# A change to a kernel

A Trainium2 kernel in Tile. Each change is traced through the code before it is run; then its result is given, and at the end why.

## The inputs

From the reference program:

~~~python
D_MODEL = 1024
BATCH = 1
SEQ = 2048
DEPTH = 1
DEC_BATCH = 8
DEC_SEQ = 4
PAST_LEN = 8192
PAGE_SIZE = 128
HEAD_DIM = 64
N_ATT_HEADS = 8
ATT_WIDTH = N_ATT_HEADS * HEAD_DIM
ATT_SCALE = HEAD_DIM ** -0.5
DILATED_GROUPS = ((128, 1), (512, 4), (2048, 16))
WINDOW_MAX = 2048
BAND_BLOCK = 128
ROPE_THETA = 10000.0
N_RET_HEADS = 4
RET_QK_DIM = 64
RET_V_DIM = 128
RET_QK_WIDTH = N_RET_HEADS * RET_QK_DIM
RET_V_WIDTH = N_RET_HEADS * RET_V_DIM
RET_CHUNK = 128
MIX_WIDTH = RET_V_WIDTH + ATT_WIDTH
IN_WIDTHS = (RET_QK_WIDTH, RET_QK_WIDTH, RET_V_WIDTH, RET_V_WIDTH, ATT_WIDTH, ATT_WIDTH, ATT_WIDTH)
IN_WIDTH = 2 * RET_QK_WIDTH + 2 * RET_V_WIDTH + 3 * ATT_WIDTH
D_FF = -(-8 * D_MODEL // (3 * 256)) * 256
N_MOD = 6
EPS = 1e-6
kernel_name = 'hymba_retention_dilated_attn_step'
_drawn_inputs = setup_inputs
def setup_inputs(seed: int = 0) -> dict:
    key = jax.random.key(seed)
    ks = jax.random.split(key, 18)
    buf = min(WINDOW_MAX, PAST_LEN)
    def nrm(k, shape, scale):
        return jax.random.normal(k, shape, jnp.float32) * scale
    return {
        'x_prompt': nrm(ks[0], (BATCH, SEQ, D_MODEL), 1.0),
        'x_sample': nrm(ks[1], (DEC_BATCH, DEC_SEQ, D_MODEL), 1.0),
        'cache_attn_k': nrm(ks[2], (DEPTH, DEC_BATCH, buf, N_ATT_HEADS, HEAD_DIM), 1.0),
        'cache_attn_v': nrm(ks[3], (DEPTH, DEC_BATCH, buf, N_ATT_HEADS, HEAD_DIM), 1.0),
        'state_ret': nrm(ks[4], (DEPTH, DEC_BATCH, N_RET_HEADS, RET_QK_DIM, RET_V_DIM), 1.0),
        'c_prompt': nrm(ks[5], (BATCH, D_MODEL), 1.0),
        'c_sample': nrm(ks[6], (DEC_BATCH, D_MODEL), 1.0),
        'w_ada': nrm(ks[7], (DEPTH, D_MODEL, N_MOD * D_MODEL), 0.5 * D_MODEL ** -0.5),
        'b_ada': nrm(ks[8], (DEPTH, N_MOD * D_MODEL), 0.02),
        'norm1_g': 1.0 + nrm(ks[9], (DEPTH, D_MODEL), 0.02),
        'w_in': nrm(ks[10], (DEPTH, D_MODEL, IN_WIDTH), D_MODEL ** -0.5),
        'w_out': nrm(ks[11], (DEPTH, MIX_WIDTH, D_MODEL), MIX_WIDTH ** -0.5),
        'norm2_g': 1.0 + nrm(ks[12], (DEPTH, D_MODEL), 0.02),
        'w_gate': nrm(ks[13], (DEPTH, D_MODEL, D_FF), D_MODEL ** -0.5),
        'w_up': nrm(ks[14], (DEPTH, D_MODEL, D_FF), D_MODEL ** -0.5),
        'w_down': nrm(ks[15], (DEPTH, D_FF, D_MODEL), D_FF ** -0.5),
        'final_g': 1.0 + nrm(ks[16], (D_MODEL,), 0.02),
    }
def setup_inputs(seed=0):
    import zlib
    import numpy as np
    out = dict(_drawn_inputs(seed))
    spreads = {}
    factors = {'cache_attn_k': 2.982, 'norm2_g': 8.0, 'final_g': 2.853}
    for name, (base, spread) in spreads.items():
        noise = np.random.default_rng([zlib.crc32(name.encode()), seed]).standard_normal(out[name].shape)
        drawn = base * np.exp(spread * noise) if base else spread * noise
        out[name] = jnp.asarray(drawn.astype(out[name].dtype))
    for name, factor in factors.items():
        out[name] = (out[name] * factor).astype(out[name].dtype)
    return out
~~~

## The kernel

This version passes the check below. Parts that the changes do not touch are left out, as marked.

~~~python
from contextlib import ExitStack
import concourse.bass as bass
import concourse.tile as tile
from concourse import mybir
from concourse._compat import with_exitstack
F32 = mybir.dt.float32
F32R = mybir.dt.float32r
AF = mybir.ActivationFunctionType
ALU = mybir.AluOpType
PSUM = bass.MemoryType.PSUM
DRAM = bass.MemoryType.DRAM
T, DM, NS, NB, NT4 = 2048, 1024, 32, 8, 4
HD, NAH, NRH, RV = 64, 8, 4, 128
DFF, NFF = 2816, 22
EPS = 1e-6
NEG = -1.0e30
HT = 1024
# ... lines 18 to 81 left out
def hybrid_step(ctx: ExitStack, tc: tile.TileContext, i: dict, o: dict):
    nc = tc.nc
    pe, act, dve, pool, sp = nc.tensor, nc.scalar, nc.vector, nc.gpsimd, nc.sync
    def f32(ap):
        return ap.bitcast(F32)
# ... lines 87 to 101 left out
    def phase():
        s = ExitStack()
        def pools(name, bufs, space=None):
            uid[0] += 1
            kw = {"reuse_waits": "tile"} if space is None else {"space": space, "reuse_waits": "tile"}
# ... lines 107 to 162 left out
    def phase_in():
        st, P = phase()
        with st:
# ... lines 166 to 204 left out
            pieces = [(j, p) for j in range(len(jobs)) for p in range(8)]
# ... lines 206 to 212 left out
                    t = wraw.tile([128, 512], F32, tag="raw", name="raw")
                    dma(t, i["w_in"][0, p * 128:(p + 1) * 128, n * 512:(n + 1) * 512])
                    raws[j, p] = t
            def split_next(eng=None):
                if nsplit[0] < len(pieces):
# ... lines 218 to 221 left out
                    hi, lo = whls[j]
# ... lines 223 to 243 left out
            def norm1a(t):
                x = xts.pop(t)
                xn = xnp.tile([128, DM], F32, tag="xn", name="xn")
                s3 = sm.tile([128, 3], F32, tag="s3", name="s3")
                act.activation(xn, x, AF.Square, accum_out=s3[:, 0:1])
                rstd_of(s3[:, 2:3], s3[:, 0:1], DM, s3[:, 1:2])
                dve.tensor_scalar(xn, x, s3[:, 2:3], None, ALU.mult)
                xns[t] = xn
            def norm1b(t):
                xn = xns.pop(t)
                h = tp.tile([128, 8, 128], F32, tag="h", name="h")
                for g in range(2):
# ... lines 256 to 258 left out
                    for k in range(4):
                        kk = 4 * g + k
                        dve.tensor_scalar(h[:, kk], pt[:, k * 128:(k + 1) * 128], modA[0][:, kk, 0:1], modB[0][:, kk, 0:1],
                                          ALU.mult, ALU.add)
# ... lines 263 to 265 left out
                pool.tensor_tensor(hl, h, f32(hh), ALU.subtract)
                hTs[t] = (hh, hl)
            def norm_sample(x, hilo_hi, hilo_lo, which, ppool):
                s3 = sm.tile([128, 3], F32, tag="s3", name="s3")
                xsn = xnp.tile([128, DM], F32, tag="xn", name="xsn")[0:NS]
                act.activation(xsn, x, AF.Square, accum_out=s3[0:NS, 0:1])
                rstd_of(s3[0:NS, 2:3], s3[0:NS, 0:1], DM, s3[0:NS, 1:2])
                dve.tensor_scalar(xsn, x, s3[0:NS, 2:3], None, ALU.mult)
                pt = ppool.tile([128, 512], F32, tag="T", name="xsT")
                v = pt[:, 0:256].rearrange("p (k b t) -> p k b t", k=8, t=4)
                for k in range(8):
                    pe.transpose(pt[:, k * 32:(k + 1) * 32], xsn[:, k * 128:(k + 1) * 128], ident[0:NS, 0:NS])
                t = tp.tile([128, 8, 128], F32, tag="h", name="hs")
                tv = t[:, 0:2, :].rearrange("p a (b t) -> p (a b) t", t=4).rearrange("p (k b) t -> p k b t", k=8)
                for b in range(NB):
                    a_ = modA[which][:, :, 1 + b:2 + b].to_broadcast([128, 8, 4])
                    b_ = modB[which][:, :, 1 + b:2 + b].to_broadcast([128, 8, 4])
                    dve.tensor_tensor(tv[:, :, b], v[:, :, b], a_, ALU.mult)
                    dve.tensor_tensor(tv[:, :, b], tv[:, :, b], b_, ALU.add)
                tf = t[:, 0:2, :].rearrange("p a n -> p (a n)").rearrange("p (k n) -> p k n", k=8)
                act.copy(hilo_hi, tf)
                dve.tensor_tensor(hilo_lo, tf, f32(hilo_hi), ALU.subtract)
            def qk_out(t, which, z):
                hi = zhp.tile([128, 512], F32R, tag="zhi", name="zhi")
                lo = zhp.tile([128, 512], F32R, tag="zlo", name="zlo")
                act.copy(hi, z)
                pool.tensor_tensor(lo, z, f32(hi), ALU.subtract)
                return t, which, hi, lo
            def qk_T(t, which, hi, lo):
                for a, s in enumerate((hi, lo)):
# ... lines 296 to 301 left out
            def gemm(t, c, j):
                hi, lo = whls[j]
                hh, hl = hTs[t]
                ps = psz.tile([128, 512], F32, tag="z", name="z")
                for k in range(8):
                    pe.matmul(ps, hh[:, k, :], hi[:, k, :], start=(k == 0), stop=False)
                    pe.matmul(ps, hh[:, k, :], lo[:, k, :], start=False, stop=False)
                for k in range(8):
                    pe.matmul(ps, hl[:, k, :], hi[:, k, :], start=False, stop=(k == 7))
                return ps
            def evac(t, c, ps):
                r0 = t * 128
                if c in (0, 3, 4):
                    tab = tabs.pop((t, c))
# ... lines 316 to 319 left out
                elif c == 1:
# ... lines 321 to 323 left out
                elif c == 2:
# ... lines 325 to 327 left out
                elif c in (3, 4):
# ... lines 329 to 333 left out
                else:
# ... lines 335 to 340 left out
                    pool.tensor_tensor(v[:, :, 0:64], zv, f32(v[:, :, 64:128]), ALU.subtract)
# ... lines 342 to 348 left out
            def sample_chunk(c, j):
                hi, lo = whls[j]
                ps = psz.tile([128, 512], F32, tag="z", name="zsps")
                for w_i, w in enumerate((hi, lo)):
# ... lines 353 to 355 left out
                s = zp.tile([128, 512], F32, tag="z", name="zs")[0:NS]
                act.copy(s, ps[32:64, :])
                dve.tensor_tensor(s, ps[0:32, :], s, ALU.add)
                if c in (0, 3, 4):
                    rotate(s, s, rots[:, 1 if c else 0].rearrange("p (o a) v d -> p o a v d", o=1), max(0, c - 2), rp, NS, "s")
                elif c == 2:
# ... lines 362 to 372 left out
            for a in range(2):
                vst.append(one.tile([128, NAH, 128], F32R, name=f"vst{a}"))
# ... lines 375 to 395 left out
            for j, (hf, c) in enumerate(jobs):
                for s in range(8):
                    t = hf * 8 + s
                    load_next()
                    tn, cn = (t + 1, c) if s < 7 else (hf * 8, c + 1) if c < 5 else (8, 0)
                    if cn in (0, 3, 4) and not (hf == 1 and c == 5 and s == 7):
                        load_tab(tn, cn)
                    if hf == 0 and c == 0:
# ... lines 404 to 411 left out
                    if len(pend) > 1 or pend and c == 5:
                        qk_T(*pend.pop(0))
                    e = evac(t, c, ps)
                    if e:
                        pend.append(e)
                    if hf == 0 and (c == 4 and s >= 5 or c == 5 and s < 5):
                        load_x(s + 3 if c == 4 else 11 + s)
                    if hf == 0 and c == 4 and s == 7:
                        norm1a(8)
                    if hf == 0 and c == 5:
# ... lines 422 to 425 left out
                if hf == 0:
                    if c == 0:
                        xs = xp.tile([128, DM], F32, tag="x", name="xs")[0:NS]
# ... lines 429 to 431 left out
                whls.pop(j)
            while pend:
                qk_T(*pend.pop(0))
            settle()
    def attention():
        st, P = phase()
        with st:
# ... lines 439 to 459 left out
            def load_qk(h):
# ... lines 461 to 465 left out
                r = slice(h * 64, h * 64 + 64)
# ... lines 467 to 485 left out
            for b in range(4):
                for j in range(2):
                    groups.append([unit(4, b, 2 * j + e) for e in range(2)])
                for j in range(2):
                    groups.append([unit(1, 4 * b + 2 * j + e) for e in range(2)])
            NG = len(groups)
            def row_max(h, gi):
# ... lines 493 to 496 left out
                for step, t0, prev, _, _, mc in groups[gi]:
# ... lines 498 to 501 left out
                    kc = slice(k0, k0 + (n - 1) * step + 1, step)
                    qc = slice(t0, t0 + 127 * step + 1, step)
                    pe.matmul(s, d["qh"][:, qc], d["ks"][:, kc], start=True, stop=False)
                    pe.matmul(s, d["ql"][0:64, qc], d["k2"][0:64, kc], start=False, stop=True)
                    todo.append((s, n, mc, off))
                junk = jk.tile([128, 512], F32, tag="j", name="junk")
                for s, n, mc, off in todo:
                    dve.tensor_tensor_reduce(out=junk[:, off - n:off], in0=s, in1=mask[:, 256 - n:256], scale=1.0, scalar=-3.0e38,
                                             op0=ALU.add, op1=ALU.max, accum_out=d["m"][:, mc:mc + 1])
# ... lines 511 to 525 left out
            def stats2(h):
# ... lines 527 to 531 left out
                dve.tensor_scalar(n[:, 0], r[:, 0], -1.0, None, ALU.mult)
                dve.scalar_tensor_tensor(n[:, 1], r[:, 0], -1.0, f32(n[:, 0]), ALU.mult, ALU.subtract)
# ... lines 534 to 538 left out
            def weights(h, gi):
# ... lines 540 to 542 left out
                ns = [256 if u[3] else 128 for u in groups[gi]]
                mk = maskr[:, 1 if groups[gi][0][0] == 1 else 0]
                if len(set(ns)) == 1:
                    m_ = mk[:, 0:ns[0]].rearrange("p (o n) -> p o n", o=1).to_broadcast([128, len(ns), ns[0]])
                    pe.matmul(ps[:, 0:sum(ns)].rearrange("p (o n) -> p o n", o=len(ns)), identr, m_, start=True, stop=False)
                else:
                    pe.matmul(ps[:, 0:384], identr, mk, start=True, stop=False)
                for x, (step, t0, _, nxt, kt, _) in enumerate(groups[gi]):
                    n = ns[x]
                    s = ps[:, off:off + n]
                    off += n
                    kc = slice(t0, t0 + 127 * step + 1, step)
# ... lines 555 to 561 left out
                    pe.matmul(s, d["k2"][0:66, kc], q2, start=False, stop=(x == len(ns) - 1))
                p = pp.tile([128, 512], F32, tag="p", name="p")
                hi = ptp.tile([128, 512], F32R, tag="ph", name="ph")
                lo = ptp.tile([128, 512], F32R, tag="pl", name="pl")
                act.activation(p[:, 0:off], ps[:, 0:off], AF.Exp)
                act.copy(hi[:, 0:off], p[:, 0:off])
                (dve if gi in DV else pool).tensor_tensor(lo[:, 0:off], p[:, 0:off], f32(hi[:, 0:off]), ALU.subtract)
                return h, gi, hi, lo
            ACC = {}
            def values(h, gi, hi, lo):
# ... lines 572 to 579 left out
                for j, (step, t0, _, nxt, kt, _) in enumerate(groups[gi]):
                    n = 256 if nxt else 128
                    for e in range(n // 128):
                        q0 = t0 + 128 * step * e
                        cs = slice(off + 128 * e, off + 128 * e + 128)
                        if step == 16:
                            todo.append(("d", slice(128 * j, 128 * j + 128), step, kt, cs))
                        else:
                            todo.append((q0 // 512, q0 % 512 // (128 if step == 1 else 1), step, kt, cs))
                    off += n
                for x, (b, oc, step, kt, cs) in enumerate(todo):
# ... lines 591 to 600 left out
                    elif step == 4:
# ... lines 602 to 604 left out
                    ph, pl = hi[:, cs], lo[:, cs]
# ... lines 606 to 610 left out
                if gi < 4:
                    ov = d["y"].rearrange("p (u r) -> p r u", r=16)[:, 4 * gi:4 * gi + 4]
                    act.copy(ov, ACC.pop("d")[0:66].rearrange("p (r u) -> p r u", r=4))
                elif (gi - 4) % 4 == 3:
                    s = slice(512 * bank, 512 * bank + 512)
                    y = d["y"][:, s].rearrange("p (i r) -> p r i", r=4)
                    dve.tensor_tensor(y, ACC.pop(bank)[0:66].rearrange("p (r i) -> p r i", r=4), y, ALU.add)
# ... lines 618 to 635 left out
            def finish1(h, bank):
                s = slice(512 * bank, 512 * bank + 512)
# ... lines 638 to 640 left out
                dve.tensor_tensor(rb, H[h]["y"][0:64, s], rb, ALU.mult)
            def finish2(h, bank):
                s = slice(512 * bank, 512 * bank + 512)
                rb = H[h].pop(("rb", bank))
                hi = fin.tile([64, 512], F32R, tag="yh", name="yh")
                lo = fin.tile([64, 512], F32R, tag="yl", name="yl")
                act.copy(hi, rb)
                dve.tensor_tensor(lo, rb, f32(hi), ALU.subtract)
                r0 = 512 + h * 64
                for a, t in enumerate((hi, lo)):
                    later(d_mix[a][r0:r0 + 64, s], t)
                if bank == 3:
                    H.pop(h)
# ... lines 654 to 662 left out
            for a in range(3):
                dve.tensor_scalar(k2s[a][64:66], zero[64:66, 0:1].to_broadcast([2, T]), 1.0, None, ALU.add)
            for t in [v16] + v1s + v4s:
                pool.tensor_scalar(t[:, :, 128:130], zero[:, 0:32].rearrange("p (b d) -> p b d", d=2), 1.0, None, ALU.add)
# ... lines 667 to 675 left out
            for n in range(A0, NAH * NG + LAG + 18):
                tick()
                h, s = divmod(n, NG)
                if 0 <= h < NAH:
                    q.append(weights(h, s))
# ... lines 681 to 690 left out
                for f in due.pop(n, []):
                    f()
                if q and (len(q) > LAG or h == NAH):
                    a = q.pop(0)
                    f = values(*a)
                    if f and f[1] == 3:
                        for x, g in ((1, den1), (3, den1r), (5, den2), (6, den2w), (8, den2r)):
                            due.setdefault(n + x, []).append(lambda h=a[0], g=g: g(h))
                        for b in range(4):
                            due.setdefault(n + 10 + b, []).append(lambda h=a[0], b=b: finish1(h, b))
                            due.setdefault(n + 11 + b, []).append(lambda h=a[0], b=b: finish2(h, b))
# ... lines 702 to 708 left out
    def mixing():
        st, P = phase()
        with st:
# ... lines 712 to 739 left out
            def rk(c):
                d = S[c]
                kz = d["kz"] = wk.tile([128, 256], F32, tag="kz", name="kz")
                pool.tensor_tensor(kz.rearrange("p (h d) -> p h d", d=64), d["z"][:, 256:512].rearrange("p (h d) -> p h d", d=64),
                                   xz.rearrange("p (h o) -> p h o", o=1).to_broadcast([128, 4, 64]), ALU.mult)
            def r1(c):
# ... lines 746 to 752 left out
                for e in range(2):
                    es = slice(64 * e, 64 * e + 64)
                    act.copy(qpad[c % 2][es, e::2], v[es])
                    if c:
                        dve.tensor_tensor(qxpad[c % 2][es, e::2], v[es], xit[es, e::2], ALU.mult)
                act.copy(kT, pt[:, 256:512].rearrange("p (k n) -> p k n", k=2))
            def r2(c):
# ... lines 760 to 764 left out
                dve.tensor_tensor(ss, sc, intra, ALU.mult)
            def r3(c):
# ... lines 767 to 779 left out
                for h in range(4):
                    act.activation(y[:, h], op[:, h], AF.Square, accum_out=st4[:, 0, h:h + 1])
                pool.tensor_scalar(st4[:, 1], st4[:, 0], 1.0 / RV, EPS, ALU.mult, ALU.add)
                pool.tensor_tensor(st4[:, 2], st4[:, 1], nhalf, ALU.pow)
                for h in range(4):
# ... lines 785 to 787 left out
                    if c:
                        dve.scalar_tensor_tensor(r, r, _gpow(h, 128), u, ALU.mult, ALU.add)
                    else:
                        dve.tensor_copy(r, u)
                for h in range(4):
                    dve.scalar_tensor_tensor(y[:, h], op[:, h], st4[:, 2, h:h + 1], z[:, 1024 + h * 128:1152 + h * 128],
                                             ALU.mult, ALU.mult)
            def r4(c):
                d = S.pop(c)
# ... lines 797 to 800 left out
                hi = wk.tile([128, 4, 128], F32R, tag="yh", name="yh")
                lo = wk.tile([128, 4, 128], F32R, tag="yl", name="yl")
                act.copy(hi, v)
                dve.tensor_tensor(lo, v, f32(hi), ALU.subtract)
                for a, s in enumerate((hi, lo)):
# ... lines 806 to 809 left out
            def ada_load():
                if apieces:
                    n, q = apieces.pop(0)
                    t = arp.tile([128, 2, 512], F32, tag="r", name="ar")
                    dma(t, i["w_ada"][0, q * 256:(q + 1) * 256, n * 512:(n + 1) * 512].rearrange("(k p) n -> p k n", p=128))
                    if q == 0:
                        b = A[n] = amod.tile([9, 512], F32, tag="b", name="ab")
                        dma(b, i["b_ada"][:, n * 512:(n + 1) * 512].to_broadcast([9, 512]))
                    araw.append((n, q, t))
            def ada_split():
                if araw:
                    n, q, t = araw.pop(0)
# ... lines 822 to 828 stand in the diff
                    return
                n, q, hi, lo = A["q"].pop(0)
                if q == 0:
                    A["ps"] = pD.tile([128, 512], F32, tag="d", name="adaps")
                ps = A["ps"]
                for k in range(2):
                    pe.matmul(ps[0:42, :], cs2[:, 2 * q + k, :], hi[:, k], start=(q == 0 and k == 0), stop=False)
                    pe.matmul(ps[0:42, :], cs2[:, 2 * q + k, :], lo[:, k], start=False, stop=(q == 3 and k == 1))
                if q == 3:
                    m = amod.tile([9, 512], F32, tag="m", name="am")
                    act.copy(m, ps[32:41, :])
                    dve.tensor_tensor(m, ps[0:9, :], m, ALU.add)
                    dve.tensor_tensor(m, m, A.pop(n), ALU.add)
# ... lines 842 to 845 left out
            def ada_T():
                if "T" not in A:
                    return
                n, m = A.pop("T")
# ... lines 850 to 869 left out
            zs = one.tile([NS, 2560], F32, name="zs")
            def sa1():
# ... lines 872 to 877 left out
                dve.tensor_tensor(kn[1], kv_, f32(kn[0]), ALU.subtract)
                for k in range(4):
                    for e in range(2):
                        ps = slice(64 * e, 64 * e + 64)
                        src = pt[ps, k * 32:k * 32 + 32].rearrange("p (b t) -> p b t", t=4)
                        act.copy(qb[0][ps, k, :, 2 * k + e, :], src)
                        dve.tensor_tensor(qb[1][ps, k, :, 2 * k + e, :], src, f32(qb[0][ps, k, :, 2 * k + e, :]), ALU.subtract)
            def sr1():
                pool.tensor_tensor(qx.rearrange("p (h d) -> p h d", d=64), zs[:, 0:256].rearrange("p (h d) -> p h d", d=64),
                                   sx[:, 0].rearrange("p (h o) -> p h o", o=1).to_broadcast([32, 4, 64]), ALU.mult)
            def sr2():
# ... lines 889 to 894 left out
                for a in range(2):
                    for e in range(2):
                        es = slice(64 * e, 64 * e + 64)
                        act.copy(qz[es, a, e::2], pt[es, 128 * a:128 * a + 64].rearrange("p (k n) -> p k n", k=2))
            def sr3():
# ... lines 900 to 902 left out
                dve.tensor_tensor(scs, ps[0:32, 0:128].rearrange("p (h n) -> p h n", h=4), sintra, ALU.mult)
# ... lines 904 to 912 left out
            def sr5():
# ... lines 914 to 916 left out
                for h in range(4):
                    act.activation(ys[:, h * 128:(h + 1) * 128], pt[0:32, h * 128:(h + 1) * 128], AF.Square,
                                   accum_out=st4s[:, 0, h:h + 1])
                pool.tensor_scalar(st4s[:, 1], st4s[:, 0], 1.0 / RV, EPS, ALU.mult, ALU.add)
                pool.tensor_tensor(st4s[:, 2], st4s[:, 1], nhalf[0:32], ALU.pow)
                for h in range(4):
                    s = slice(h * 128, (h + 1) * 128)
                    dve.scalar_tensor_tensor(ys[:, s], pt[0:32, s], st4s[:, 2, h:h + 1], zs[:, 1024 + h * 128:1152 + h * 128],
                                             ALU.mult, ALU.mult)
            def sr6():
# ... lines 927 to 931 left out
                dve.tensor_tensor(mixs[:, 0:4, 32:64], v, f32(mixs[:, 0:4, 0:32]), ALU.subtract)
            KZ = {}
            def sk(b):
                k = KZ[b] = swk.tile([32, 4, 64], F32, tag="kzb", name="kzb")
                pool.tensor_tensor(k, zs[:, 256:512].rearrange("p (h d) -> p h d", d=64),
                                   sx[:, 1 + b].rearrange("p (h o) -> p h o", o=1).to_broadcast([32, 4, 64]), ALU.mult)
            def su(b):
                k = KZ.pop(b)
# ... lines 940 to 943 left out
                for h in range(4):
                    pr, off = h // 2, 64 * (h % 2)
                    r = st0[off:off + 64, b, pr, :]
                    dve.scalar_tensor_tensor(r, r, _gpow(h, 4), pu[off:off + 64, pr * 256 + 2 * off:pr * 256 + 2 * off + 128], ALU.mult,
                                             ALU.add)
# ... lines 949 to 951 left out
            raw, KT, VH, B = {}, {}, {}, {}
            def load_kv(which, x):
# ... lines 954 to 956 left out
                t = raw[which, x] = kvp.tile([128, 512], F32, tag=which, name=f"s{which}")
# ... lines 958 to 962 left out
                if which == "v" and n == 0:
                    vn = raw["n", b] = vnp.tile([4, 512], F32, tag="vn", name="vn")
                    dma(vn, d_zs[4 * b:4 * b + 4, 2560:3072])
            def k_T(x):
                k = raw.pop(("k", x))
# ... lines 968 to 974 left out
                dve.tensor_tensor(kl, v, f32(kh), ALU.subtract)
                KT[x] = (kh, kl)
            def scores(x):
                b, n = divmod(x, 7)
                kh, kl = KT.pop(x)
# ... lines 980 to 982 left out
                    B[b]["ps"] = pS.tile([128, 512], F32, tag="s", name="sps")
                d = B[b]
                ps = d["ps"]
                parts = [(kh, kl, slice(0, 128), slice(128 * (n % 4), 128 * (n % 4) + 128))]
                if n == 6:
                    parts.append((kn[0], kn[1], slice(4 * b, 4 * b + 4), slice(384, 388)))
# ... lines 989 to 994 left out
                if n in (3, 6):
                    hf = n // 4
                    w = 388 if hf else 512
                    dve.tensor_tensor_reduce(out=d["S"][:, 512 * hf:512 * hf + w], in0=ps[0:32, 0:w],
                                             in1=smask[:, 512 * hf:512 * hf + w], scale=1.0, scalar=-3.0e38, op0=ALU.add,
                                             op1=ALU.max, accum_out=d["m"][:, hf:hf + 1])
                if n == 6:
                    m, S_ = d["m"], d["S"]
                    dve.tensor_tensor(m[:, 0:1], m[:, 0:1], m[:, 1:2], ALU.max)
                    dve.tensor_scalar(m[:, 0:1], m[:, 0:1], -1.0, None, ALU.mult)
                    act.activation(S_, S_, AF.Exp, bias=m[:, 0:1], accum_out=m[:, 2:3])
                    dve.reciprocal(m[:, 3:4], m[:, 2:3])
            def weights_T(b):
# ... lines 1008 to 1016 left out
                dve.tensor_tensor(PT[:, 0:7, 32:64], pv, f32(PT[:, 0:7, 0:32]), ALU.subtract)
                dve.tensor_tensor(PT[0:4, 7, 32:64], pt[0:4, 224:256], f32(PT[0:4, 7, 0:32]), ALU.subtract)
            def v_split(x):
                b, n = divmod(x, 7)
                v = raw.pop(("v", x))
# ... lines 1022 to 1024 left out
                pool.tensor_tensor(vl, v, f32(vh), ALU.subtract)
                VH[x] = (vh, vl)
                if n == 0:
                    vn = raw.pop(("n", b))
# ... lines 1029 to 1031 left out
                    pool.tensor_tensor(vnl, vn, f32(vnh), ALU.subtract)
                    VH["n", b] = (vnh, vnl)
            def values(x):
# ... lines 1035 to 1039 left out
                for a, v in enumerate(VH.pop(x)):
                    pe.matmul(po[0:64], d["PT"][:, n, :], v, start=(n == 0 and a == 0), stop=False)
                if n == 6:
                    for a, v in enumerate(VH.pop(("n", b))):
# ... lines 1044 to 1046 left out
                    dve.tensor_tensor(t, po[0:32], t, ALU.add)
                    dve.scalar_tensor_tensor(t, t, d["m"][:, 3:4], sblk, ALU.mult, ALU.mult)
            def gather(b):
                t = B.pop(b)["t"]
# ... lines 1051 to 1055 left out
                dve.tensor_tensor(mixs[:, 4:8, 32 + 4 * b:36 + 4 * b], v, f32(mixs[:, 4:8, 4 * b:4 * b + 4]), ALU.subtract)
# ... lines 1057 to 1081 left out
            dve.tensor_tensor(cs2[:, :, 32:41], csT, f32(cs2[:, :, 0:9]), ALU.subtract)
# ... lines 1083 to 1087 left out
            nada = 0
            for s in range(NP + VL + 3):
                tick()
                load_kv("k", s + 3)
                load_kv("v", s - VL + 3)
                if s % 3 == 0 and s // 3 + 1 < 16:
                    r0_(s // 3 + 1)
                if s == 0:
                    sa1()
                    rk(0)
                if s < NP:
                    k_T(s)
# ... lines 1100 to 1110 stand in the diff
                    if c < 16:
                        r1(c)
                    if 0 <= c - 1 < 16:
                        r3(c - 1)
                elif p == 1 and c < 16:
                    r2(c)
                    if c + 1 < 16:
                        rk(c + 1)
                elif p == 2 and 0 <= c - 1 < 16:
                    r4(c - 1)
# ... lines 1121 to 1126 stand in the diff
                if 0 <= s - VL - 1 < NP:
                    values(s - VL - 1)
                b, n = divmod(s - VL - 9, 7)
                if n == 0 and 0 <= b < 8:
                    gather(b)
                if s >= 2 and side:
                    f = side.pop(0)
                    if f:
                        f()
            while araw or A.get("q") or "T" in A:
                ada_T()
                ada_split()
# ... lines 1139 to 1142 left out
    def phase_out(h2):
        st, P = phase()
        with st:
# ... lines 1146 to 1151 left out
            hp = P("ohl", 1)
# ... lines 1153 to 1155 left out
            w = [one.tile([128, 8, DM], F32R, name=f"wo{a}") for a in range(2)]
            g1 = one.tile([128, DM], F32, name="g1b")
# ... lines 1158 to 1163 left out
            def load_x(t):
                x = Xs[t] = xp.tile([128, DM], F32, tag="x", name="ox")
                dma(x, i["x_prompt"][0, t * 128:(t + 1) * 128, :])
            load(0)
            for k in range(8):
                t = (xp, x1p, xnp)[k % 3].tile([128, DM], F32, tag=("x", "x1", "xn")[k % 3], name="wor")
                dma(t, i["w_out"][0, k * 128:(k + 1) * 128, :])
                act.copy(w[0][:, k], t)
                dve.tensor_tensor(w[1][:, k], t, f32(w[0][:, k]), ALU.subtract)
            dma(g1, d_g[0:1, 0, :].to_broadcast([128, DM]))
            def stage1(t):
                m = L.pop(t)
                pss = [psz.tile([128, 512], F32, tag="z", name="oz") for c in range(2)]
                if t == 0:
                    for k in range(8):
                        for c, ps in enumerate(pss):
                            cs = slice(c * 512, c * 512 + 512)
                            pe.matmul(ps, m[0][:, k], w[0][:, k, cs], start=(k == 0), stop=False)
                            pe.matmul(ps, m[0][:, k], w[1][:, k, cs], start=False, stop=False)
                            pe.matmul(ps, m[1][:, k], w[0][:, k, cs], start=False, stop=(k == 7))
                else:
                    for c, ps in enumerate(pss):
                        cs = slice(c * 512, c * 512 + 512)
                        for k in range(8):
                            pe.matmul(ps, m[0][:, k], w[0][:, k, cs], start=(k == 0), stop=False)
                            pe.matmul(ps, m[0][:, k], w[1][:, k, cs], start=False, stop=False)
                        for k in range(8):
                            pe.matmul(ps, m[1][:, k], w[0][:, k, cs], start=False, stop=(k == 7))
                return pss
            def stage1e(t, pss):
                x = Xs.pop(t)
                x1 = x1p.tile([128, DM], F32, tag="x1", name="x1")
                s3 = smo.tile([128, 4], F32, tag="s3", name="os3")
                xn = Xn[t] = xnp.tile([128, DM], F32, tag="xn", name="oxn")
                for c, ps in enumerate(pss):
                    cs = slice(c * 512, c * 512 + 512)
                    dve.tensor_tensor(x1[:, cs], ps, g1[:, cs], ALU.mult)
                    dve.tensor_tensor(x1[:, cs], x1[:, cs], x[:, cs], ALU.add)
                    act.activation(xn[:, cs], x1[:, cs], AF.Square, accum_out=s3[:, c:c + 1])
                later(d_x1[t * 128:(t + 1) * 128, :], x1)
                pool.tensor_tensor(s3[:, 0:1], s3[:, 0:1], s3[:, 1:2], ALU.add)
                pool.tensor_scalar(s3[:, 2:3], s3[:, 0:1], 1.0 / DM, EPS, ALU.mult, ALU.add)
                pool.tensor_tensor(s3[:, 3:4], s3[:, 2:3], nhalf[:, 0:1], ALU.pow)
                dve.tensor_scalar(xn, x1, s3[:, 3:4], None, ALU.mult)
            def stage2(t):
                xn = Xn.pop(t)
                h = h_p.tile([128, 8, 128], F32, tag="h", name="oh")
                for g in range(2):
# ... lines 1212 to 1214 left out
                    for k in range(4):
# ... lines 1216 to 1219 left out
                        else:
                            dve.tensor_scalar(h[:, kk], v, modA[1][:, kk, 0:1], modB[1][:, kk, 0:1], ALU.mult, ALU.add)
# ... lines 1222 to 1224 left out
                else:
                    hh = hp.tile([128, 8, 128], F32R, tag="hh", name="ohh")
                    hl = hp.tile([128, 8, 128], F32R, tag="hl", name="ohl")
                act.copy(hh, h)
                pool.tensor_tensor(hl, h, f32(hh), ALU.subtract)
# ... lines 1230 to 1233 left out
            def sample1():
                x1s = SM["x1"] = one.tile([NS, DM], F32, name="x1s")
                g1s = xp.tile([128, DM], F32, tag="x", name="g1s")[0:NS]
                for b in range(NB):
                    dma(g1s[4 * b:4 * b + 4, :], d_g[1 + b:2 + b, 0, :].to_broadcast([4, DM]))
                xs = xp.tile([128, DM], F32, tag="x", name="oxs")[0:NS]
                dma(xs, i["x_sample"].rearrange("b t d -> (b t) d"))
                for c in range(2):
                    cs = slice(c * 512, c * 512 + 512)
                    ps = psz.tile([128, 512], F32, tag="z", name="ozs")
                    for a in range(2):
                        for k in range(8):
                            pe.matmul(ps[0:64], mixs[:, k, :], w[a][:, k, cs], start=(a == 0 and k == 0), stop=(a == 1 and k == 7))
                    act.copy(x1s[:, cs], ps[32:64])
                    dve.tensor_tensor(x1s[:, cs], ps[0:32], x1s[:, cs], ALU.add)
                dve.tensor_tensor(x1s, x1s, g1s, ALU.mult)
                dve.tensor_tensor(x1s, x1s, xs, ALU.add)
                later(d_x1s, x1s)
                xn = SM["xn"] = one.tile([NS, DM], F32, name="oxns")
                s3 = smo.tile([128, 4], F32, tag="s3", name="os3")
                act.activation(xn, x1s, AF.Square, accum_out=s3[0:NS, 0:1])
                rstd_of(s3[0:NS, 2:3], s3[0:NS, 0:1], DM, s3[0:NS, 1:2])
                dve.tensor_scalar(xn, x1s, s3[0:NS, 2:3], None, ALU.mult)
            def sample2():
# ... lines 1258 to 1260 left out
                for k in range(8):
                    pe.transpose(pt[:, k * 32:(k + 1) * 32], xn[:, k * 128:(k + 1) * 128], ident[0:NS, 0:NS])
                t = one.tile([128, 8, 32], F32, name="ohs")
                tv = t.rearrange("p k (b t) -> p k b t", t=4)
                for b in range(NB):
                    dve.tensor_tensor(tv[:, :, b], v[:, :, b], modA[1][:, :, 1 + b:2 + b].to_broadcast([128, 8, 4]), ALU.mult)
                    dve.tensor_tensor(tv[:, :, b], tv[:, :, b], modB[1][:, :, 1 + b:2 + b].to_broadcast([128, 8, 4]), ALU.add)
# ... lines 1268 to 1270 left out
                dve.tensor_tensor(hl, t, f32(hh), ALU.subtract)
                for a, s in enumerate((hh, hl)):
                    later(d_h2[a][:, T:T + NS].rearrange("(k p) n -> p k n", p=128), s)
# ... lines 1274 to 1285 left out
                    sample1()
                if 1 <= n < 17:
                    stage2(n - 1)
                if n == 6:
                    sample2()
                if n + 1 < 16:
                    load_x(n + 1)
                if pss:
                    stage1e(n, pss)
            settle()
    def phase_ff(h2):
        st, P = phase()
# ... lines 1298 to 1304 stand in the diff
            tp = P("ft", 2)
            accp = P("facc", 1)
            smf = P("fsm", 4)
            xo = P("fx", 3)
            psg = P("fpg", 4, PSUM)
            psd = P("fpd", 4, PSUM)
            seqf = [(hf, f) for hf in range(2) for f in range(NFF)]
# ... lines 1312 to 1318 stand in the diff
            def load_next():
                if nl[0] < len(pieces):
                    n, w, p = pieces[nl[0]]
                    nl[0] += 1
                    f = seqf[n][1]
                    if w == "d":
                        t = wdr.tile([128, 512], F32, tag="d", name="dr")
                        dma(t, i["w_down"][0, f * 128:(f + 1) * 128, p * 512:(p + 1) * 512])
                    else:
                        t = wr.tile([128, 4, 128], F32, tag="g", name="gr")
                        src = i["w_gate"] if w == "g" else i["w_up"]
                        dma(t, src[0, p * 512:(p + 1) * 512, f * 128:(f + 1) * 128].rearrange("(k p) n -> p k n", p=128))
                    raw[n, w, p] = t
            def split_next(eng=None):
                if ns_[0] < len(pieces):
                    n, w, p = pieces[ns_[0]]
                    ns_[0] += 1
                    t = raw.pop((n, w, p))
                    if w == "d":
                        if p == 0:
                            W[n, w] = [wd.tile([128, DM], F32R, tag=f"d{a}", name=f"d{a}") for a in range(2)]
                        hi, lo = (a[:, p * 512:p * 512 + 512] for a in W[n, w])
                    else:
                        hi, lo = W[n, w, p] = [gu.tile([128, 4, 128], F32R, tag=f"g{a}", name=f"g{a}") for a in range(2)]
                    act.copy(hi, t)
                    (eng or pool).tensor_tensor(lo, t, f32(hi), ALU.subtract)
# ... lines 1345 to 1349 left out
            g2 = one.tile([128, DM], F32, name="g2b")
            fg = one.tile([128, DM], F32, name="fgb")
            dma(g2, d_g[0:1, 1, :].to_broadcast([128, DM]))
            dma(fg, i["final_g"].rearrange("(o d) -> o d", o=1).to_broadcast([128, DM]))
            def load_h2(hf, c):
                c0, n = CH[hf][c]
                for a in range(2):
                    dma(h2[c][a][:, :, 0:n], d_h2[a][:, hf * HT + c0:hf * HT + c0 + n].rearrange("(k p) n -> p k n", p=128))
            FF, FS = {}, {}
            GU = {}
            def gate_up(n, c):
                hf, f = seqf[n]
                if c == 0:
                    GU[0] = [[W.pop((n, w, p)) for p in range(2)] for w in "gu"]
                    FF[n] = [ffp.tile([128, HT], F32R, tag=f"f{a}", name=f"f{a}") for a in range(2)]
                ff = FF[n]
                c0, w = CH[hf][c]
                xh, xl = (t[:, :, 0:w] for t in h2[c])
                pss = []
                for ww in GU[0]:
                    ps = psg.tile([128, 512], F32, tag="g", name="fg")
# ... lines 1371 to 1376 left out
                    pss.append(ps)
                sg = tp.tile([128, 384], F32, tag="sg", name="sg")
                act.activation(sg[:, 0:w], pss[0][:, 0:w], AF.Silu)
                dve.tensor_tensor(sg[:, 0:w], pss[1][:, 0:w], sg[:, 0:w], ALU.mult)
                np_ = min(c0 + w, HT) - c0
                act.copy(ff[0][:, c0:c0 + np_], sg[:, 0:np_])
                pool.tensor_tensor(ff[1][:, c0:c0 + np_], sg[:, 0:np_], f32(ff[0][:, c0:c0 + np_]), ALU.subtract)
                if np_ < w:
                    fs = FS[n] = ffp.tile([128, 64], F32R, tag="fs", name="fs")
                    act.copy(fs[:, 0:32], sg[:, np_:w])
                    pool.tensor_tensor(fs[:, 32:64], sg[:, np_:w], f32(fs[:, 0:32]), ALU.subtract)
                for _ in range(2):
                    load_next()
# ... lines 1390 to 1396 stand in the diff
                if t == 8:
                    for q, n in enumerate(ns):
                        for a in range(2):
                            pe.matmul(ps[0:64], FS[n], W[n, "d"][a][:, cs], start=(q == 0 and a == 0),
                                      stop=(q == len(ns) - 1 and a == 1))
                    acc, ps = acs[:, cs], ps[0:64]
                else:
                    tt = slice(t * 128, t * 128 + 128)
                    for q, n in enumerate(ns):
                        d, f = W[n, "d"], FF[n]
                        pe.matmul(ps, f[0][:, tt], d[0][:, cs], start=(q == 0), stop=False)
# ... lines 1408 to 1501 stand in the diff
            h2p = P("h2", 1)
            h2 = [[h2p.tile([128, 8, n], F32R, name=f"h2{c}{a}") for a in range(2)] for c, (_, n) in enumerate(CH[1])]
            phase_out(h2)
            phase_ff(h2)
    with tc.manual_schedule():
        phase_in()
        attention()
        mixing()
        phase_tail()
_INS = ["x_prompt", "x_sample", "cache_attn_k", "cache_attn_v", "state_ret", "c_prompt", "c_sample", "w_ada", "b_ada",
        "norm1_g", "w_in", "w_out", "norm2_g", "w_gate", "w_up", "w_down", "final_g"]
# ... lines 1513 to 1535 left out
~~~

## The check

Each version is built for the chip and then run in the instruction-level simulator with its race detector on. The run must end, and the outputs must be finite and agree with the reference within bounds. A version can fail by a data race, a semaphore race, a deadlock, NaN or inf, wrong values, a read of memory that it has not written, or a refusal by the build. The simulator fills memory that was never written with NaN and refuses most reads of bytes that still belong to an earlier tile. Tile gives a tile its slot at its first write; tiles of one tag take their slots in the order in which the code first writes them, while other ready work may be reordered; a deadlock over slots is found when the kernel is built. The race detector takes semaphore waits and drains, with what follows from them, as order. Queue order serves between TensorE's matmuls and transposes, except in the row-tile case below; on another engine it does not order a compute instruction's write after an earlier compute instruction's read, whatever the distance. It also counts as data races, when nothing orders them, two engines on one PSUM bank and 32-partition quadrant, reads included; two matmuls from different row tiles of one tiling mode into one bank and quadrant; and two Pool instructions in which different Q7 cores both read or both write the same 16 partitions, the cores being counted from each operand's start partition. A wait on an engine's compute instruction covers its earlier compute instructions. Most reads of SBUF or PSUM bytes last written under another tensor's name are refused, padding included.

## Change 1, to the kernel above

~~~diff
--- before.py
+++ after.py
@@ -822,7 +822,8 @@
                     hi = ahl.tile([128, 2, 512], F32R, tag="h", name="ah")
                     lo = ahl.tile([128, 2, 512], F32R, tag="l", name="al")
                     act.copy(hi, t)
-                    pool.tensor_tensor(lo, t, f32(hi), ALU.subtract)
+                    pool.tensor_tensor(lo[:, 0], t[:, 0], f32(hi[:, 0]), ALU.subtract)
+                    dve.tensor_tensor(lo[:, 1], t[:, 1], f32(hi[:, 1]), ALU.subtract)
                     A.setdefault("q", []).append((n, q, hi, lo))
             def ada_mm():
                 if not A.get("q"):
@@ -1100,11 +1101,10 @@
                 if 0 <= s - VL < NP:
                     v_split(s - VL)
                 c, p = divmod(s - 1, 3)
-                ada = nada < 34 and nada * 52 <= s * 34
+                ada = nada < 35 and nada * 52 <= s * 35
                 if ada:
                     ada_load()
                     ada_T()
-                    ada_split()
                 if 1 <= s <= NP:
                     scores(s - 1)
                 if p == 0:
@@ -1121,6 +1121,7 @@
                 if ada:
                     nada += 1
                     ada_mm()
+                    ada_split()
                 b, n = divmod(s - 8, 7)
                 if n == 1 and 0 <= b < 8:
                     weights_T(b)
@@ -1298,7 +1299,7 @@
         with st:
             one = P("fo", 1)
             wr = P("fwr", 3)
-            gu = P("fgu", 7)
+            gu = P("fgu", 6)
             wd = P("fwd", 2)
             wdr = P("fwdr", 2)
             ffp = P("fff", 2)
@@ -1312,7 +1313,7 @@
             NF = len(seqf)
             pieces = [(0, "g", 0), (0, "g", 1), (0, "u", 0), (0, "u", 1)]
             for n in range(NF):
-                pieces += [(n + 1, "g", 0), (n + 1, "g", 1), (n + 1, "u", 0), (n, "d", 0), (n, "d", 1), (n + 1, "u", 1)]
+                pieces += [(n + 1, "g", 0), (n + 1, "g", 1), (n, "d", 0), (n, "d", 1), (n + 1, "u", 0), (n + 1, "u", 1)]
             pieces = [p for p in pieces if p[0] < NF]
             raw, W = {}, {}
             nl, ns_ = [0], [0]
@@ -1390,7 +1391,7 @@
                     split_next()
             accs = [accp.tile([128, DM], F32, name=f"acc{t}") for t in range(8)]
             acs = one.tile([64, DM], F32, name="accs")
-            def down(ns, t, c):
+            def down(ns, t, c, raw=False):
                 f0 = seqf[ns[0]][1]
                 cs = slice(c * 512, c * 512 + 512)
                 ps = psd.tile([128, 512], F32, tag="d", name="fd")
@@ -1408,94 +1409,124 @@
                         pe.matmul(ps, f[0][:, tt], d[1][:, cs], start=False, stop=False)
                         pe.matmul(ps, f[1][:, tt], d[0][:, cs], start=False, stop=(q == len(ns) - 1))
                     acc = accs[t][:, cs]
+                if raw:
+                    return ps
                 if f0 == 0:
                     act.copy(acc, ps)
                 else:
                     dve.tensor_tensor(acc, ps, acc, ALU.add)
-            X = {}
+            X = {"as": one.tile([NS, DM], F32, name="fas")}
+            TM = {}
             def rows(hf, t):
                 return slice(hf * HT + t * 128, hf * HT + t * 128 + 128)
-            def fin_load(hf, t):
+            def pre_load(hf, t):
                 x = X[hf, t] = xo.tile([128, DM], F32, tag="x", name="fx")
                 if t < 8:
                     dma(x, d_x1[rows(hf, t), :])
                 else:
                     dma(x[0:NS], d_x1s)
-                    g = X["g2s"] = xo.tile([128, DM], F32, tag="x", name="g2s")
+                    g = X["g2s"] = one.tile([NS, DM], F32, name="g2s")
                     for b in range(NB):
                         dma(g[4 * b:4 * b + 4, :], d_g[1 + b:2 + b, 1, :].to_broadcast([4, DM]))
-            def fin1(hf, t):
-                x = X[hf, t]
+            def pre(hf, t):
+                x = X.pop((hf, t))
                 if t < 8:
                     a, g, np_ = accs[t], g2, 128
                 else:
                     a, g, np_ = X["as"], X["g2s"], NS
-                    act.copy(a[0:NS], acs[32:64])
-                    dve.tensor_tensor(a[0:NS], acs[0:32], a[0:NS], ALU.add)
-                dve.tensor_tensor(a[0:np_], a[0:np_], g[0:np_], ALU.mult)
-                pool.tensor_tensor(a[0:np_], a[0:np_], x[0:np_], ALU.add)
-            def fin2(hf, t):
-                x = X.pop((hf, t))
+                    act.copy(a, acs[32:64])
+                    dve.tensor_tensor(a, acs[0:32], a, ALU.add)
+                dve.tensor_tensor(a, a, g, ALU.mult)
+                pool.tensor_tensor(a, a, x[0:np_], ALU.add)
+            def last_sum(ns, hf, t):
+                x = TM[hf, t] = xo.tile([128, DM], F32, tag="x", name="ft")
+                if t < 8:
+                    for c in range(2):
+                        cs = slice(c * 512, c * 512 + 512)
+                        dve.tensor_tensor(x[:, cs], down(ns, t, c, True), g2[:, cs], ALU.mult)
+                    pool.tensor_tensor(accs[t], accs[t], x, ALU.add)
+                else:
+                    x = x[0:NS]
+                    for c in range(2):
+                        cs = slice(c * 512, c * 512 + 512)
+                        ps = down(ns, t, c, True)
+                        act.copy(x[:, cs], ps[32:64])
+                        dve.tensor_tensor(x[:, cs], ps[0:32], x[:, cs], ALU.add)
+                    dve.tensor_tensor(x, x, X["g2s"], ALU.mult)
+                    pool.tensor_tensor(X["as"], X["as"], x, ALU.add)
+            def fin_rms(hf, t):
+                x = TM[hf, t]
                 np_ = 128 if t < 8 else NS
                 a = accs[t] if t < 8 else X["as"]
                 s3 = smf.tile([128, 3], F32, tag="s3", name="fs3")[0:np_]
-                x, a = x[0:np_], a[0:np_]
-                act.activation(x, a, AF.Square, accum_out=s3[:, 0:1])
+                act.activation(x[0:np_], a, AF.Square, accum_out=s3[:, 0:1])
                 pool.tensor_scalar(s3[:, 1:2], s3[:, 0:1], 1.0 / DM, EPS, ALU.mult, ALU.add)
                 pool.tensor_tensor(s3[:, 2:3], s3[:, 1:2], nhalf[0:np_, 0:1], ALU.pow)
-                dve.scalar_tensor_tensor(x, a, s3[:, 2:3], fg[0:np_], ALU.mult, ALU.mult)
+                X["s", hf, t] = s3
+            def fin_out(hf, t):
+                x = TM.pop((hf, t))
+                np_ = 128 if t < 8 else NS
+                a = accs[t] if t < 8 else X["as"]
+                x = x[0:np_]
+                dve.scalar_tensor_tensor(x, a, X.pop(("s", hf, t))[:, 2:3], fg[0:np_], ALU.mult, ALU.mult)
                 if t < 8:
                     dma(o["y_prompt"][0, rows(hf, t), :], x)
                 else:
                     dma(o["y_sample"].rearrange("b t d -> (b t) d"), x)
+            fq = []
+            def fin_step(ns, hf, t):
+                if len(fq) > 1:
+                    fin_out(*fq[-2])
+                if fq:
+                    fin_rms(*fq[-1])
+                if t is not None:
+                    last_sum(ns, hf, t)
+                    fq.append((hf, t))
+                elif fq:
+                    fq.append(None)
+            def fin_end():
+                fin_out(*fq[-2])
+                fin_rms(*fq[-1])
+                fin_out(*fq[-1])
+                fq.clear()
             SLOT = [range(0, 3), range(3, 6), range(6, 9)]
-            fq = []
-            def fin_step(hf, t):
-                fq.append((hf, t))
-                fin1(hf, t)
-                if len(fq) > 1:
-                    fin2(*fq.pop(0))
             for n in range(NF):
                 hf, f = seqf[n]
                 for c in range(3):
+                    if n == NF - 1 and c == 2:
+                        for t in range(5):
+                            fin_step([n - 1, n], 1, t)
                     gate_up(n, c)
-                    if n == NF - 1 and c == 0:
+                    if n == 0 or n == NF - 1:
                         continue
-                    if n == NF - 1:
-                        for t in SLOT[c - 1]:
-                            fin_load(1, t)
-                            for q in range(2):
-                                down([n - 1, n], t, q)
-                            fin_step(1, t)
-                        continue
-                    if n and seqf[n - 1][1] == NFF - 1 and c == 0:
-                        fin_load(0, 0)
+                    hp, fp = seqf[n - 1]
                     for t in SLOT[c]:
-                        if n == 0 or t == 8 and seqf[n - 1][0] == 0:
+                        if t == 8 and hp == 0:
                             continue
-                        last0 = seqf[n - 1] == (0, NFF - 1)
-                        if last0 and t + 1 < 8:
-                            fin_load(0, t + 1)
+                        ahead = fp == NFF - 2 and hp == 0 or fp == NFF - 3 and hp == 1
+                        if (hp, fp) == (0, NFF - 1):
+                            fin_step([n - 1], 0, t)
+                            continue
+                        if ahead:
+                            if t == 0:
+                                pre_load(hp, 0)
+                            if t + 1 < (9 if hp else 8):
+                                pre_load(hp, t + 1)
                         for q in range(2):
                             down([n - 1], t, q)
-                        if last0:
-                            fin_step(0, t)
+                        if ahead:
+                            pre(hp, t)
                     if n == NFF - 1:
                         load_h2(1, c)
-                if n and seqf[n - 1] == (0, NFF - 1):
-                    fin2(*fq.pop(0))
+                if (n and seqf[n - 1] == (0, NFF - 1)):
+                    fin_end()
                 if n and n < NF - 1:
                     W.pop((n - 1, "d"))
                     FF.pop(n - 1)
             n = NF - 1
-            X["as"] = one.tile([128, DM], F32, name="fas")
-            for t in (8, 6, 7):
-                fin_load(1, t)
-                for q in range(2):
-                    down([n - 1, n], t, q)
-                fin_step(1, t)
-            while fq:
-                fin2(*fq.pop(0))
+            for t in (5, 8, 6, 7):
+                fin_step([n - 1, n], 1, t)
+            fin_end()
     def phase_tail():
         st, P = phase()
         with st:
~~~

### Trace

1. The diff, hunk by hunk.
 - `ada_split`: the low half is made by two instructions, Pool on `lo[:, 0]` and Vector on `lo[:, 1]` (tags h, l of `ahl`).
 - Mixing loop: 35 ada steps instead of 34, and `ada_split` moves behind `ada_mm`.
 - `gu` goes from 7 to 6 buffers (tags g0, g1, 2 KiB per slot each).
 - `pieces`: each block becomes g g d d u u instead of g g u d d u.
 - `down` gains `raw`, which returns the PSUM tile.
 - `fin_load`/`fin1`/`fin2` become `pre_load`, `pre`, `last_sum`, `fin_rms`, `fin_out`, `fin_step`, `fin_end`. `as` and `g2s` become [32, 1024] tiles of `one`; `xo` keeps 3 buffers.
 - Main loop: the residual is added one or two blocks early, and t = 0..4 of the last block run before `gate_up(43, 2)`.

2. The `ada_split` operands. `lo`, `t` and `hi` are [128, 2, 512] in SBUF. `pool.tensor_tensor(lo[:, 0], ...)` writes 512 columns and `dve.tensor_tensor(lo[:, 1], ...)` the other 512, both from partition 0. No PSUM operand goes to Pool, and both Vector inputs start in quadrant 0. `hi[:, k]` and `lo[:, k]`, k = 0, 1, are fully written before `ada_mm`. Closed.

3. Does moving the split break the pipeline? At ada step k, `ada_mm` pops the entry appended at step k-1, and then `ada_split` appends the next. At the first step `if not A.get("q")` returns. At most one entry is queued at a time, and the old hi/lo pair has been read by the matmuls before the new one is written, so even one `ahl` buffer would do. Order q = 0..3 is kept, so `start` and `stop` fall on the same matmuls.

4. The bias tile `A[n]` is popped by the q == 3 product, now one ada step later. `ada_load` stands before `ada_mm`. If no piece were loaded ahead, the load for n+1 would come before `A.pop(n)`, needing two `b` slots where one served before. The `amod` count and the prefill are left out, so this stays a residual doubt. With one piece ahead the old code already overlaps two bias tiles, and the new code still needs two.

5. The ada count. Twelve chunks of 512 make up w_ada; four serve the first modulation and eight remain, giving 32 pieces of 256 rows. The extra delay is one step and the limit grows by one. `nada*52 <= s*35` lets the step with nada = 34 run at s = 51. The closing `while araw or A.get("q") or "T" in A` handles leftovers. Closed apart from step 4.

6. Six `gu` buffers. `split_next()` (line 1390) sits in the same `for _ in range(2)` as `load_next()`, so three `gate_up` calls split six pieces per n. Suppose four pieces are split at the start; `gate_up(0, 0)` needs them. During n four tiles are live. After c = 0: (n+1, g0), (n+1, g1), six live. After c = 1: the d pieces, still six. After c = 2 the matmuls of n are issued, its four tiles are at their last readers, and u0, u1 take their slots. The old order wrote u0 after c = 1, seven live, which agrees with the old constant. A start of five split pieces would need seven now. Lines 1345 to 1349 are left out, but four is what the first block consumes.

7. Raw tiles: `wr` has 3 and `wdr` 2. Loads and splits alternate, so the question is the largest window of consecutive pieces. The old sequence holds u g g u, so a window of four would need four `wr` slots; three is the widest window that fits. In the repeating blocks of the new sequence windows of three are ggd, gdd, ddu, duu, uug, ugg; with the start and the end too, at most three g/u and two d. Both counts still hold.

8. Are the weights ready? Pieces of n: d0, d1 after `gate_up(n, 1)`, used at n+1. u0, u1 of n+1 come after `gate_up(n, 2)`, before `gate_up(n+1, 0)` pops them. For n = 43 the filter leaves d0, d1, split after `gate_up(43, 0)`. `W[42, "d"]` and `W[43, "d"]` fill the two `wd` buffers; the last reader of `W[41, "d"]` is in n = 42.

9. Does `last_sum` for t = 0..4 before `gate_up(43, 2)` read unwritten FF columns? t = 4 ends at column 640. Half 1 has 1024 + 32 = 1056 columns, and `sg` is 384 wide, so the third chunk starts at 672 or later. Chunks 0 and 1 cover 640. t = 5 to 8 run after the third chunk, and `FS[43]` is written in it. `FS[42]` and `FS[43]` occupy the two fs slots; `FS[41]` was last read in n = 42. Closed.

10. The arithmetic of half 0. At n = 21, fp = 20: `down([20])`, then `pre`: acc = acc·g2 + x1. At n = 22, `last_sum([21])`: x = ps·g2, acc += x. Every f is counted once. `accs` is overwritten by `act.copy(acc, ps)` only at n = 23 after `fin_out`. In half 1, fp = 19 at n = 42 gets `pre`, and [42, 43] (f = 20, 21) come in `last_sum`. Blocks 0..19 and 20..21 are complete. For n = 43 the `continue` skips ordinary downs, so nothing is added twice.

11. The sample rows. `pre(1, 8)` runs after `down([41], 8)`: `act.copy(a, acs[32:64])`, add `acs[0:32]`, times g2s, plus `x[0:32]`. All 32 rows of g2s come from eight DMAs of four rows. In `last_sum`, `down` returns `ps[0:64]`; `ps[32:64]` is copied to SBUF first, so the Vector add has one PSUM input. The Trainium skill's PSUM page allows at most one tensor input from PSUM; this holds, and for t < 8 the other input is `g2`. `fin_rms` and `fin_out` touch only `x[0:32]`.

12. The queue `fq`. Call 1 sums t0. Call 2: rms(t0), sum t1. Call 3: out(t0), rms(t1), sum t2. `fin_end` after eight calls: out(t6), rms(t7), out(t7), then clear. At the end the order is 0..4, 5, 8, 6, 7, nine tiles; out(6), rms(7), out(7) close it. No entry is emitted twice. Live `xo` tiles: one leaving by DMA, one after its square, one being summed: three. `pre_load` keeps two. `s3` has four buffers and two are live.

13. Is the square write `act.activation(x[0:np_], a, ...)` safe against the Pool add that reads x? It needs that add's result in `a`, a true dependence across engines, for which the wait is generated. Pool operands all start at partition 0, so each core keeps its own partitions.

14. Space. `as` keeps its 4096 bytes per partition, `g2s` adds 4096, and one `gu` buffer of g0 and g1 frees 2 × 2048. The sum is unchanged. The parameter `raw` hides the dict only inside `down`, which does not use it.

15. Weighing. The riskiest new access is the early read of `FF[43]` before the third chunk, closed by the 384-column width of `sg`. The six `gu` slots are exactly enough under the new piece order. What remains is slot deadlock at build from unseen counts (steps 4 and 6), possible but not supported by a printed line. The forecast is that the version passes.

Verdict before the run: it passes the check (chance of passing: 82 in 100).

### Result

The version passed the check.

## Why change 1 passed

A near version deadlocked:

~~~text
DeadlockException: Deadlock detected!
Tile gr_17269 (needed by I-17270, InstDMACopy from kernel.py::90) is waiting for a slot of tag 'g' of pool 'fwr57' (bufs=3); all of that tag's slots are held by gr_17071, gr_17174, gr_17265.
Tile g0_17170 (needed by I-17172, InstTensorCopy from kernel.py::1344) is waiting for a slot of tag 'g0' (without tag= or offset=, a tile's tag is its name) of pool 'fgu58' (bufs=6); all of that tag's slots are held by g0_16872, g0_16878, g0_16939, g0_17010, g0_17073, g0_17079.
[cut]
~~~

From that version to this one:

~~~diff
--- before.py
+++ after.py
@@ -1314,5 +1314,5 @@
             pieces = [(0, "g", 0), (0, "g", 1), (0, "u", 0), (0, "u", 1)]
             for n in range(NF):
-                pieces += [(n + 1, "g", 0), (n + 1, "g", 1), (n + 1, "u", 0), (n, "d", 0), (n, "d", 1), (n + 1, "u", 1)]
+                pieces += [(n + 1, "g", 0), (n + 1, "g", 1), (n, "d", 0), (n, "d", 1), (n + 1, "u", 0), (n + 1, "u", 1)]
             pieces = [p for p in pieces if p[0] < NF]
             raw, W = {}, {}
~~~

The easiest place to break was the cut of pool `fgu` to six slots. Each block n reads four `g0` tiles in all three `gate_up` calls, and each call issues two splits at its end.

With `(n + 1, "g", 0), (n + 1, "g", 1), (n, "d", 0), (n, "d", 1), (n + 1, "u", 0), (n + 1, "u", 1)`, and four pieces split at the start, the first call's splits bring the live count to six. The second call's splits use only `wd`. Both u pieces come after the third call's matmuls, when the four old tiles have had their last readers.

The near version differs only in this order. It splits `(n + 1, "u", 0)` after the second call, a seventh tile, while the third call must still read the four old ones. Its message fits: `g0_17170` waits with all six `g0` slots held, and `gr_17269` waits because the three raw `g` slots are held as well. Likely `act.copy(hi, t)` for the u piece stands ahead of the work that would free a slot. The slot counts and holders come from the message, the order from the code.

On a chip. No chip run of this version is shown, and a pass in the simulator leaves that open.

The trace in hindsight. The forecast was right. Step 6 decided it: six live tiles in the new order, seven in the old. The near run confirms that the old order fails with six.

Step 12 has one false count: for `s3`, "two are live". `fin_out` pops the older `s3` before `fin_rms` makes the next, so one is held in issue order; four buffers suffice either way.

Step 4 left the bias slots of `amod` open, and step 6 the number of pieces split at the start. Both rested on left-out lines, as did the raw look-ahead in step 7 and the modulation split in step 5. The pass settles that none of them breaks the check; it does not show the left-out values.

To carry over. When a buffer count is cut in a software-pipelined weight stream, count the live tiles after each call's splits, against the last call that reads the old ones. A piece split before that call needs its own slot if its split stands ahead of the work that would free one, so check the piece order together with the count.
